# A change to a kernel

A Trainium2 kernel in Tile. Each change is traced through the code before it is run; then its result is given, and at the end why.

## The inputs

From the reference program:

~~~python
D_MODEL = 1024
BATCH = 1
SEQ = 1024
DEPTH = 2
MIX_WIDTH = D_MODEL
A_HEADS = 4
A_HEAD_DIM = MIX_WIDTH // 2 // A_HEADS
A_WIDTH = A_HEADS * A_HEAD_DIM
B_HEADS = 4
B_HEAD_DIM = MIX_WIDTH // 2 // B_HEADS
B_WIDTH = B_HEADS * B_HEAD_DIM
IN_AB = A_WIDTH + 2 * B_WIDTH
CONV_WIDTH = 31
POOL_WINDOWS = (2, 4, 8, 16)
C_GROUPS = len(POOL_WINDOWS)
C_GROUP_DIM = D_MODEL // C_GROUPS
D_FF = int(math.ceil((8 * D_MODEL / 3) / 256) * 256)
N_EVEN = (DEPTH + 1) // 2
N_ODD = DEPTH // 2
RMS_EPS = 1e-6
LN_EPS = 1e-5
kernel_name = "hybrid_fnet_conformer_poolformer_encoder"
_drawn_inputs = setup_inputs
def setup_inputs(seed: int = 0) -> dict:
    key = jax.random.key(seed)
    ks = jax.random.split(key, 20)
    f32 = jnp.float32
    nrm = lambda k, shape, fan_in: jax.random.normal(k, shape, f32) * (fan_in ** -0.5)
    gain = lambda k, shape: 1.0 + 0.05 * jax.random.normal(k, shape, f32)
    return {
        "x": jax.random.normal(ks[0], (BATCH, SEQ, D_MODEL), f32),
        "norm_mix_g": gain(ks[1], (DEPTH, D_MODEL)),
        "norm_ffn_g": gain(ks[2], (DEPTH, D_MODEL)),
        "w_in_ab": nrm(ks[3], (N_EVEN, D_MODEL, IN_AB), D_MODEL),
        "fnet_map": nrm(ks[4], (N_EVEN, A_HEADS, A_HEAD_DIM, A_HEAD_DIM), A_HEAD_DIM),
        "conv_w": nrm(ks[5], (N_EVEN, CONV_WIDTH, B_WIDTH), CONV_WIDTH),
        "conv_b": 0.02 * jax.random.normal(ks[6], (N_EVEN, B_WIDTH), f32),
        "conv_ln_g": gain(ks[7], (N_EVEN, B_WIDTH)),
        "conv_ln_b": 0.02 * jax.random.normal(ks[8], (N_EVEN, B_WIDTH), f32),
        "w_out_ab": nrm(ks[9], (N_EVEN, MIX_WIDTH, D_MODEL), MIX_WIDTH),
        "pool_map": nrm(ks[10], (N_ODD, C_GROUPS, C_GROUP_DIM, C_GROUP_DIM), C_GROUP_DIM),
        "pool_scale": 1.0 + 0.1 * jax.random.normal(ks[11], (N_ODD, D_MODEL), f32),
        "ffn_w_gate": nrm(ks[12], (DEPTH, D_MODEL, D_FF), D_MODEL),
        "ffn_w_up": nrm(ks[13], (DEPTH, D_MODEL, D_FF), D_MODEL),
        "ffn_w_down": nrm(ks[14], (DEPTH, D_FF, D_MODEL), D_FF),
        "final_g": gain(ks[15], (D_MODEL,)),
    }
def setup_inputs(seed=0):
    import zlib
    import numpy as np
    out = dict(_drawn_inputs(seed))
    spreads = {}
    factors = {'conv_b': 3.744, 'conv_ln_b': 7.314}
    for name, (base, spread) in spreads.items():
        noise = np.random.default_rng([zlib.crc32(name.encode()), seed]).standard_normal(out[name].shape)
        drawn = base * np.exp(spread * noise) if base else spread * noise
        out[name] = __import__('jax').numpy.asarray(drawn.astype(out[name].dtype))
    for name, factor in factors.items():
        out[name] = (out[name] * factor).astype(out[name].dtype)
    return out
~~~

## The kernel

This version passes the check below.

~~~python
import math
from contextlib import ExitStack
import numpy as np
import concourse.bass as bass
import concourse.tile as tile
from concourse import mybir
from concourse._compat import with_exitstack
F32 = mybir.dt.float32
F32R = mybir.dt.float32r
AF = mybir.ActivationFunctionType
ALU = mybir.AluOpType
PSUM = bass.MemoryType.PSUM
P = 128
S = 1024
D = 1024
KD = D // P
FF = 2816
NF = FF // P
TH = 512
TAPS = 31
PAD = TAPS // 2
UW = S + 2 * PAD
GROUPS = [4, 4, 4, 4, 4, 2]
WINDOWS = (2, 4, 8, 16)
RMS_EPS = 1e-6
LN_EPS = 1e-5
HALVES = (slice(0, TH), slice(TH, S))
V_MIX, V_FFN, V_FIN, V_CB, V_LG, V_LB, V_PS = 0, 16, 32, 40, 44, 48, 52
NV = 60
@with_exitstack
def trunk(ctx: ExitStack, tc: tile.TileContext, xT, vecs, cw, w_in, w_out, fmap, pmap,
          wg, wu, wd, cen_m, dft_h, dft_l, seq_h, seq_l, out):
    nc = tc.nc
    const = ctx.enter_context(tc.tile_pool(name="const", bufs=1))
    psum = ctx.enter_context(tc.tile_pool(name="psum", bufs=1, space=PSUM))
    arena = ctx.enter_context(tc.tile_pool(name="arena", bufs=1))
    def big(name, dt=F32, shape=(P, 1024)):
        return arena.tile(list(shape), dt, tag="big", name=name, bufs=30)
    def wide(name, cols=UW, dt=F32):
        return arena.tile([P, cols], dt, tag="wide", name=name, bufs=4)
    def half(name, dt=F32):
        return arena.tile([P, TH], dt, tag="half", name=name, bufs=14)
    def bank():
        return psum.tile([P, TH], F32, tag="ps", name="ps", bufs=6)
    TT = nc.vector.tensor_tensor
    STT = nc.vector.scalar_tensor_tensor
    vec = const.tile([P, NV], F32, name="vec")
    nc.scalar.dma_start(vec, vecs)
    cwt = const.tile([P, 4, TAPS], F32, name="cwt")
    nc.scalar.dma_start(cwt, cw)
    ones = const.tile([P, P], F32, name="ones")
    nc.vector.memset(ones, 1.0 / P)
    onesd = const.tile([P, P], F32, name="onesd")
    nc.vector.memset(onesd, 1.0 / D)
    cen = const.tile([P, P], F32, name="cen")
    nc.scalar.dma_start(cen, cen_m)
    eps = const.tile([P, 2], F32, name="eps")
    nc.vector.memset(eps[:, 0:1], RMS_EPS)
    nc.vector.memset(eps[:, 1:2], LN_EPS)
    gneg = const.tile([P, NV], F32, name="gneg")
    nc.vector.tensor_scalar(out=gneg, in0=vec, scalar1=-0.5, scalar2=None, op0=ALU.mult)
    def split(hi, lo, src, eng=None):
        nc.scalar.copy(hi, src)
        (eng or nc.vector).tensor_tensor(out=lo, in0=src, in1=hi.bitcast(F32), op=ALU.subtract)
    def mm3(ps, lhs, rhs, start, stop):
        (lh, ll), (rh, rl) = lhs, rhs
        nc.tensor.matmul(ps, lh, rh, start=start, stop=False)
        nc.tensor.matmul(ps, lh, rl, start=False, stop=False)
        nc.tensor.matmul(ps, ll, rh, start=False, stop=stop)
    def load_w(src, cols=1024, eng=None):
        raw = arena.tile([P, 1024], F32, tag="raw", name="raw", bufs=3)
        nc.sync.dma_start(raw[:, :cols], src)
        wh = arena.tile([P, 1024], F32R, tag="w", name="wh", bufs=6)
        wl = arena.tile([P, 1024], F32R, tag="w", name="wl", bufs=6)
        split(wh[:, :cols], wl[:, :cols], raw[:, :cols], eng)
        return wh, wl
    def wslice(w, i):
        return w[0][:, i * P:(i + 1) * P], w[1][:, i * P:(i + 1) * P]
    def rsqrt2(ps, e):
        y, v = half("y"), half("v")
        nc.scalar.activation(y, ps, AF.Abs_reciprocal_sqrt, bias=eps[:, e:e + 1])
        STT(out=v, in0=ps, scalar=(RMS_EPS, LN_EPS)[e], in1=y, op0=ALU.add, op1=ALU.mult)
        TT(out=v, in0=v, in1=y, op=ALU.mult)
        STT(out=v, in0=v, scalar=-3.0, in1=y, op0=ALU.add, op1=ALU.mult)
        return v
    def sq_acc(acc, src, first):
        if first:
            nc.scalar.activation(acc, src, AF.Square)
        else:
            sq = half("sq")
            nc.scalar.activation(sq, src, AF.Square)
            TT(out=acc, in0=acc, in1=sq, op=ALU.add)
    def inv_from(acc):
        ps = bank()
        nc.tensor.matmul(ps, onesd, acc, start=True, stop=True)
        return rsqrt2(ps, 0)
    def inv_rms(xs, t):
        acc = half("acc")
        for k in range(KD):
            sq_acc(acc, xs[k][:, HALVES[t]], k == 0)
        return inv_from(acc)
    gx_h = [big(f"gxh{k}", F32R) for k in range(KD)]
    gx_l = [big(f"gxl{k}", F32R) for k in range(KD)]
    def load_x(t):
        hs = HALVES[t]
        acc = half("acc")
        for k in range(KD):
            xin = half("xin")
            nc.sync.dma_start(xin, xT[k][:, hs])
            g = gneg[:, V_MIX + k:V_MIX + k + 1]
            nc.scalar.activation(gx_h[k][:, hs], xin, AF.Copy, scale=g)
            STT(out=gx_l[k][:, hs], in0=xin, scalar=g, in1=gx_h[k][:, hs].bitcast(F32),
                op0=ALU.mult, op1=ALU.subtract)
            sq_acc(acc, xin, k == 0)
        return inv_from(acc)
    def in_w(m):
        return load_w(w_in[m])
    def in_mm(w, t):
        ps = bank()
        for k in range(KD):
            mm3(ps, wslice(w, k), (gx_h[k][:, HALVES[t]], gx_l[k][:, HALVES[t]]), k == 0, k == KD - 1)
        return ps
    invs = [None, None]
    us = [wide(f"u{c}") for c in range(4)]
    for u in us:
        nc.gpsimd.memset(u[:, 0:PAD], 0.0)
        nc.gpsimd.memset(u[:, PAD + S:UW], 0.0)
    def vg(c, t, wv, wgt):
        pv, pg = in_mm(wv, t), in_mm(wgt, t)
        vt, g = half("vt"), half("g")
        TT(out=vt, in0=pv, in1=invs[t], op=ALU.mult)
        TT(out=g, in0=pg, in1=invs[t], op=ALU.mult)
        nc.scalar.activation(g, g, AF.Sigmoid)
        TT(out=us[c][:, PAD + t * TH:PAD + (t + 1) * TH], in0=vt, in1=g, op=ALU.mult)
    wv = in_w(4)
    invs[0] = load_x(0)
    wgt = in_w(8)
    vg(0, 0, wv, wgt)
    invs[1] = load_x(1)
    vg(0, 1, wv, wgt)
    for c in range(1, 4):
        w1 = in_w(4 + c), in_w(8 + c)
        for t in range(2):
            vg(c, t, *w1)
    df_hl = half("df_hl", F32R)
    df_h, df_l = df_hl[:, 0:2 * P], df_hl[:, 2 * P:4 * P]
    nc.gpsimd.dma_start(df_h, dft_h)
    nc.gpsimd.dma_start(df_l, dft_l)
    fm_h, fm_l = load_w(fmap, 512)
    tb_h = [big(f"tbh{i}", F32R, (P, 2, 4, P)) for i in range(2)]
    tb_l = [big(f"tbl{i}", F32R, (P, 2, 4, P)) for i in range(2)]
    for i in range(2):
        ps = bank()
        mm3(ps, (df_h[:, i * P:(i + 1) * P], df_l[:, i * P:(i + 1) * P]),
            (fm_h[:, :512], fm_l[:, :512]), True, True)
        psv = ps.rearrange("p (h e) -> p h e", h=4)
        for hh in range(2):
            pv = psv[:, 2 * hh:2 * hh + 2, :]
            nc.scalar.copy(tb_h[hh][:, :, i, :], pv)
            TT(out=tb_l[hh][:, :, i, :], in0=pv, in1=tb_h[hh][:, :, i, :].bitcast(F32), op=ALU.subtract)
    for dst in tb_h + tb_l:
        nc.vector.tensor_scalar(out=dst[:, :, 2:4, :], in0=dst[:, :, 0:2, :].bitcast(F32),
                                scalar1=-1.0, scalar2=None, op0=ALU.mult)
    sq_h, sq_l = [None] * 4, [None] * 4
    def load_seq(c):
        sq_h[c], sq_l[c] = big(f"sqh{c}", F32R), big(f"sql{c}", F32R)
        nc.gpsimd.dma_start(sq_h[c], seq_h[c])
        nc.gpsimd.dma_start(sq_l[c], seq_l[c])
    load_seq(0)
    load_seq(1)
    z_h, z_l = [], []
    for h in range(4):
        w = in_w(h)
        at = big("at")
        for t in range(2):
            TT(out=at[:, HALVES[t]], in0=in_mm(w, t), in1=invs[t], op=ALU.mult)
        zs = half("zs")
        z_h.append(big("zh", F32R))
        z_l.append(big("zl", F32R))
        q = [at[:, a * 256:(a + 1) * 256] for a in range(4)]
        z0, z1 = zs[:, 0:256], zs[:, 256:512]
        TT(out=z0, in0=q[0], in1=q[2], op=ALU.add)
        TT(out=z1, in0=q[1], in1=q[3], op=ALU.add)
        TT(out=q[0], in0=q[0], in1=q[2], op=ALU.subtract)
        TT(out=q[1], in0=q[1], in1=q[3], op=ALU.subtract)
        TT(out=q[2], in0=z0, in1=z1, op=ALU.add)
        TT(out=q[3], in0=z0, in1=z1, op=ALU.subtract)
        split(z_h[h], z_l[h], at)
    load_seq(2)
    load_seq(3)
    PLAN = ([(2, 1)], [(0, 1), (1, 2)], [(3, 1)], [(0, 1), (1, 0)])
    yb_h = [big(f"ybh{k}", F32R) for k in range(4)] + [None] * 4
    yb_l = [big(f"ybl{k}", F32R) for k in range(4)] + [None] * 4
    for cp in range(2):
        for h in range(4):
            yv_h = yb_h[h].rearrange("p (d c) -> p c d", c=4)
            yv_l = yb_l[h].rearrange("p (d c) -> p c d", c=4)
            wcs = []
            for c in (2 * cp, 2 * cp + 1):
                ps = bank()
                psv = ps.rearrange("p (j n) -> p j n", j=2)
                for j in range(2):
                    n = len(PLAN[c])
                    for i, (zi, tb) in enumerate(PLAN[c]):
                        o = zi * 256 + j * P
                        rhs = tuple(tt[h // 2][:, h % 2, tb:tb + 2, :].rearrange("p a e -> p (a e)")
                                    for tt in (tb_h, tb_l))
                        mm3(psv[:, j, :], (z_h[h][:, o:o + P], z_l[h][:, o:o + P]), rhs, i == 0, i == n - 1)
                wh, wl = half("wch", F32R), half("wcl", F32R)
                nc.scalar.copy(wh, ps)
                TT(out=wl, in0=ps, in1=wh.bitcast(F32), op=ALU.subtract)
                wcs.append((wh, wl))
            ps = bank()
            psv = ps.rearrange("p (c n) -> p c n", c=2)
            for ci, (wh, wl) in enumerate(wcs):
                c = 2 * cp + ci
                n = 0
                for j in range(2):
                    for r in range(2):
                        o = (j * 2 + r) * P
                        g = (r * 2 + j) * 256
                        mm3(psv[:, ci, :], (wh[:, o:o + P], wl[:, o:o + P]),
                            (sq_h[c][:, g:g + 256], sq_l[c][:, g:g + 256]), n == 0, n == 3)
                        n += 1
            nc.scalar.copy(yv_h[:, 2 * cp:2 * cp + 2, :], psv)
            TT(out=yv_l[:, 2 * cp:2 * cp + 2, :], in0=psv,
               in1=yv_h[:, 2 * cp:2 * cp + 2, :].bitcast(F32), op=ALU.subtract)
    xs = [big(f"x{k}") for k in range(KD)]
    for k in range(KD):
        nc.sync.dma_start(xs[k], xT[k])
    def op_one(hf, w, m, t):
        ks = range(4 * hf, 4 * hf + 4)
        ps = bank()
        for k in ks:
            mm3(ps, wslice(w, (k % 4) * 2 + m % 2),
                (yb_h[k][:, HALVES[t]], yb_l[k][:, HALVES[t]]), k == ks[0], k == ks[-1])
        TT(out=xs[m][:, HALVES[t]], in0=ps, in1=xs[m][:, HALVES[t]], op=ALU.add)
    for mp in range(4):
        w = load_w(w_out[mp])
        for m in (2 * mp, 2 * mp + 1):
            for t in range(2):
                op_one(0, w, m, t)
    def conv_dve(c):
        acc = psum.tile([P, S], F32, tag="acc", name="acc", bufs=1)
        cv = []
        for i in range(TAPS - 1):
            wv = cwt[:, c, i:i + 1]
            src = us[c][:, i:i + S]
            if i == 0:
                nc.vector.tensor_scalar(out=acc, in0=src, scalar1=wv,
                                        scalar2=vec[:, V_CB + c:V_CB + c + 1],
                                        op0=ALU.mult, op1=ALU.add)
            else:
                STT(out=acc, in0=src, scalar=wv, in1=acc, op0=ALU.mult, op1=ALU.add)
        for t in range(2):
            cv.append(half("cv"))
            o = TAPS - 1 + t * TH
            STT(out=cv[t], in0=us[c][:, o:o + TH], scalar=cwt[:, c, TAPS - 1:TAPS],
                in1=acc[:, HALVES[t]], op0=ALU.mult, op1=ALU.add)
        return cv
    def conv_pool(c):
        cv = []
        for t in range(2):
            a = half("cv")
            cv.append(a)
            for i in range(TAPS):
                wv = cwt[:, c, i:i + 1]
                src = us[c][:, i + t * TH:i + (t + 1) * TH]
                if i == 0:
                    nc.scalar.activation(a, src, AF.Identity, scale=wv, bias=vec[:, V_CB + c:V_CB + c + 1])
                else:
                    pr = arena.tile([P, TH], F32, tag="pr", name="pr", bufs=2)
                    nc.scalar.activation(pr, src, AF.Copy, scale=wv)
                    nc.gpsimd.tensor_tensor(out=a, in0=a, in1=pr, op=ALU.add)
        return cv
    def conv_ln(c, cv):
        yb_h[4 + c], yb_l[4 + c] = big(f"ybh{4 + c}", F32R), big(f"ybl{4 + c}", F32R)
        for t in range(2):
            hs = HALVES[t]
            ps = bank()
            nc.tensor.matmul(ps, cen, cv[t], start=True, stop=True)
            sq = half("sq")
            nc.scalar.activation(sq, ps, AF.Square)
            ps2 = bank()
            nc.tensor.matmul(ps2, ones, sq, start=True, stop=True)
            rs = rsqrt2(ps2, 1)
            TT(out=rs, in0=ps, in1=rs, op=ALU.mult)
            sv = half("sv")
            nc.scalar.activation(sv, rs, AF.Silu, bias=vec[:, V_LB + c:V_LB + c + 1],
                                 scale=gneg[:, V_LG + c:V_LG + c + 1])
            split(yb_h[4 + c][:, hs], yb_l[4 + c][:, hs], sv)
    cvs = [conv_pool(0)] + [None] * 3
    for c in range(1, 4):
        cvs[c] = conv_dve(c)
        conv_ln(c, cvs[c])
        if c == 1:
            conv_ln(0, cvs[0])
    for t in range(2):
        for mp in range(4):
            w = load_w(w_out[4 + mp])
            for m in (2 * mp, 2 * mp + 1):
                op_one(1, w, m, t)
    def ffn(layer):
        h_h = [big(f"hh{k}", F32R) for k in range(KD)]
        h_l = [big(f"hl{k}", F32R) for k in range(KD)]
        gcol = V_FFN + 8 * layer
        for t in range(2):
            inv = inv_rms(xs, t)
            for k in range(KD):
                hf = half("hf")
                STT(out=hf, in0=xs[k][:, HALVES[t]], scalar=gneg[:, gcol + k:gcol + k + 1],
                    in1=inv, op0=ALU.mult, op1=ALU.mult)
                split(h_h[k][:, HALVES[t]], h_l[k][:, HALVES[t]], hf)
        acts = {}
        def gate_up(f):
            g_w = load_w(wg[layer, f])
            u_w = load_w(wu[layer, f])
            alloc = wide if f % 4 == 0 else big
            a_h, a_l = alloc("ah", dt=F32R), alloc("al", dt=F32R)
            acts[f] = (a_h, a_l)
            for t in range(2):
                hs = HALVES[t]
                pg, pu = bank(), bank()
                for ps, w in ((pg, g_w), (pu, u_w)):
                    for k in range(KD):
                        mm3(ps, wslice(w, k), (h_h[k][:, hs], h_l[k][:, hs]), k == 0, k == KD - 1)
                s = half("s")
                nc.scalar.activation(s, pg, AF.Silu)
                TT(out=s, in0=pu, in1=s, op=ALU.mult)
                split(a_h[:, hs], a_l[:, hs], s)
        offs = [sum(GROUPS[:i]) for i in range(len(GROUPS))]
        def down(gi):
            gk = GROUPS[gi]
            base = offs[gi] * P * D
            def wload(mp):
                n = P * gk * 256
                src = wd[layer, base + mp * n:base + (mp + 1) * n].rearrange("(p q) -> p q", p=P)
                return load_w(src, gk * 256)
            def one(w, m, t):
                hs = HALVES[t]
                ps = bank()
                for i in range(gk):
                    a_h, a_l = acts[offs[gi] + i]
                    mm3(ps, wslice(w, i * 2 + m % 2), (a_h[:, hs], a_l[:, hs]), i == 0, i == gk - 1)
                TT(out=xs[m][:, hs], in0=ps, in1=xs[m][:, hs], op=ALU.add)
            if gi == len(GROUPS) - 1:
                for t in range(2):
                    for mp in range(4):
                        w = wload(mp)
                        for m in (2 * mp, 2 * mp + 1):
                            one(w, m, t)
            else:
                for mp in range(4):
                    w = wload(mp)
                    for m in (2 * mp, 2 * mp + 1):
                        for t in range(2):
                            one(w, m, t)
        ends = {offs[i] + GROUPS[i] - 1: i for i in range(len(GROUPS))}
        for f in range(NF):
            gate_up(f)
            if f - 1 in ends:
                down(ends[f - 1])
        down(len(GROUPS) - 1)
    ffn(0)
    invs = [inv_rms(xs, t) for t in range(2)]
    M = 8
    HW = S + 2 * M
    for g, w in enumerate(WINDOWS):
        pw = load_w(pmap[g], 512)
        pairs = []
        for kk in range(2):
            k = 2 * g + kk
            hp = wide("hp", HW)
            nc.gpsimd.memset(hp[:, 0:M], 0.0)
            nc.gpsimd.memset(hp[:, M + S:HW], 0.0)
            for t in range(2):
                STT(out=hp[:, M + t * TH:M + (t + 1) * TH], in0=xs[k][:, HALVES[t]],
                    scalar=gneg[:, V_MIX + 8 + k:V_MIX + 8 + k + 1], in1=invs[t],
                    op0=ALU.mult, op1=ALU.mult)
            cur, width, step = hp, HW, 1
            while step < w:
                nxt = wide("pw", HW)
                width -= step
                TT(out=nxt[:, 0:width], in0=cur[:, 0:width], in1=cur[:, step:step + width], op=ALU.add)
                cur, step = nxt, 2 * step
            off = M - w // 2
            d = big("pd")
            hv = hp[:, M:M + S]
            STT(out=d, in0=cur[:, off:off + S], scalar=1.0 / w, in1=hv, op0=ALU.mult, op1=ALU.subtract)
            for pos in list(range(w // 2)) + list(range(S - w // 2 + 1, S)):
                cnt = min(pos + w // 2, S) - max(pos - w // 2, 0)
                STT(out=d[:, pos:pos + 1], in0=cur[:, off + pos:off + pos + 1], scalar=1.0 / cnt,
                    in1=hv[:, pos:pos + 1], op0=ALU.mult, op1=ALU.subtract)
            dh, dl = big("dh", F32R), big("dl", F32R)
            split(dh, dl, d)
            pairs.append((dh, dl))
        for mi in range(2):
            m = 2 * g + mi
            for t in range(2):
                hs = HALVES[t]
                ps = bank()
                for kk in range(2):
                    mm3(ps, wslice(pw, kk * 2 + mi), (pairs[kk][0][:, hs], pairs[kk][1][:, hs]),
                        kk == 0, kk == 1)
                STT(out=xs[m][:, hs], in0=ps, scalar=vec[:, V_PS + m:V_PS + m + 1], in1=xs[m][:, hs],
                    op0=ALU.mult, op1=ALU.add)
    ffn(1)
    for t in range(2):
        hs = HALVES[t]
        inv = inv_rms(xs, t)
        for k in range(KD):
            o = half("o")
            STT(out=o, in0=xs[k][:, hs], scalar=gneg[:, V_FIN + k:V_FIN + k + 1], in1=inv,
                op0=ALU.mult, op1=ALU.mult)
            nc.sync.dma_start(out[k][:, hs], o)
def _round_f32r(a):
    b = np.ascontiguousarray(a, np.float32).view(np.uint32).astype(np.uint64)
    b = (b + 0x7FF + ((b >> 12) & 1)) & 0xFFFFF000
    return b.astype(np.uint32).view(np.float32)
def _pair(a):
    hi = _round_f32r(a.astype(np.float32))
    return hi, (a.astype(np.float32) - hi).astype(np.float32)
def _tables():
    i = np.arange(P)
    ang = 2.0 * np.pi * np.outer(i, i) / P
    norm = 1.0 / math.sqrt(S * P)
    dft = np.concatenate([np.sin(ang), np.cos(ang)], 1)
    b = np.arange(256)
    d = np.arange(256)
    blocks = []
    for c in range(4):
        th = 2.0 * np.pi * ((np.outer(b, 4 * d + c)) % S) / S
        for fn in (np.cos, np.sin):
            m = fn(th) * norm
            for j in range(2):
                blocks.append(m[j * P:(j + 1) * P])
    seq = np.concatenate(blocks, 1).reshape(P, 4, 1024).transpose(1, 0, 2)
    return _pair(dft) + _pair(seq)
def _cols(v):
    return np.ascontiguousarray(v.reshape(-1, P).T)
def kernel(**inputs):
    import concourse.bacc as _bacc
    from concourse.bass_utils import run_bass_kernel_spmd as _run
    f = {k: np.ascontiguousarray(v) for k, v in inputs.items()}
    a = {}
    a["xT"] = np.ascontiguousarray(f["x"][0].T).reshape(KD, P, S)
    a["vecs"] = np.concatenate(
        [_cols(f["norm_mix_g"]), _cols(f["norm_ffn_g"]), _cols(f["final_g"]), _cols(f["conv_b"]),
         _cols(f["conv_ln_g"]), _cols(f["conv_ln_b"]), _cols(f["pool_scale"])], 1)
    a["cw"] = np.ascontiguousarray(f["conv_w"][0].reshape(TAPS, 4, P).transpose(2, 1, 0))
    def tiles(w, mw):
        k, m = w.shape
        return np.ascontiguousarray(
            w.reshape(k // P, P, m // mw, mw).transpose(2, 1, 0, 3)).reshape(m // mw, P, k // P * mw)
    a["w_in"] = tiles(f["w_in_ab"][0], P)
    wo = f["w_out_ab"][0]
    a["w_out"] = np.concatenate([tiles(wo[:512], 256), tiles(wo[512:], 256)], 0)
    a["fmap"] = np.ascontiguousarray(f["fnet_map"][0].transpose(1, 0, 2)).reshape(P, 512)
    a["pmap"] = np.stack([tiles(f["pool_map"][0, g], 256)[0] for g in range(4)])
    a["wg"] = np.stack([tiles(f["ffn_w_gate"][l], P) for l in range(2)])
    a["wu"] = np.stack([tiles(f["ffn_w_up"][l], P) for l in range(2)])
    wd = []
    for l in range(2):
        parts, o = [], 0
        for g in GROUPS:
            parts.append(tiles(f["ffn_w_down"][l, o * P:(o + g) * P], 256).reshape(-1))
            o += g
        wd.append(np.concatenate(parts))
    a["wd"] = np.stack(wd)
    a["cen"] = (np.eye(P) - 1.0 / P).astype(np.float32)
    a["dft_h"], a["dft_l"], a["seq_h"], a["seq_l"] = _tables()
    nc = _bacc.Bacc("TRN2", target_bir_lowering=False, num_devices=1)
    arrays, args = {}, []
    for name, v in a.items():
        v = np.ascontiguousarray(v)
        arrays[f"in_{name}"] = v
        args.append(nc.dram_tensor(f"in_{name}", v.shape, mybir.dt.from_np(v.dtype), kind="ExternalInput").ap())
    args.append(nc.dram_tensor("out_0", (KD, P, S), F32, kind="ExternalOutput").ap())
    with tile.TileContext(nc) as tc:
        trunk(tc, *args)
    r = _run(nc, [arrays], core_ids=[0])
    got = np.asarray(r.results[0]["out_0"]).reshape(D, S)
    return np.ascontiguousarray(got.T).reshape(1, S, D)
~~~

## The check

Each version is built for the chip and then run in the instruction-level simulator with its race detector on. The run must end, and the outputs must be finite and agree with the reference within bounds. A version can fail by a data race, a semaphore race, a deadlock, NaN or inf, wrong values, a read of memory that it has not written, or a refusal by the build. The simulator fills memory that was never written with NaN and refuses most reads of bytes that still belong to an earlier tile. Tile gives a tile its slot at its first write; tiles of one tag take their slots in the order in which the code first writes them, while other ready work may be reordered; a deadlock over slots is found when the kernel is built.

## Change 1, to the kernel above

~~~diff
--- before.py
+++ after.py
@@ -39,21 +39,23 @@
     def wide(name, cols=UW, dt=F32):
         return arena.tile([P, cols], dt, tag="wide", name=name, bufs=4)
     def half(name, dt=F32):
-        return arena.tile([P, TH], dt, tag="half", name=name, bufs=14)
-    def bank():
-        return psum.tile([P, TH], F32, tag="ps", name="ps", bufs=6)
+        return arena.tile([P, TH], dt, tag="half", name=name, bufs=8)
+    def small(name, dt=F32):
+        return arena.tile([P, TH], dt, tag="ln", name=name, bufs=4)
+    def bank(tag="ps"):
+        return psum.tile([P, TH], F32, tag=tag, name=tag, bufs=4 if tag == "ps" else 2)
     TT = nc.vector.tensor_tensor
     STT = nc.vector.scalar_tensor_tensor
     vec = const.tile([P, NV], F32, name="vec")
-    nc.scalar.dma_start(vec, vecs)
+    nc.gpsimd.dma_start(vec, vecs)
     cwt = const.tile([P, 4, TAPS], F32, name="cwt")
-    nc.scalar.dma_start(cwt, cw)
+    nc.gpsimd.dma_start(cwt, cw)
     ones = const.tile([P, P], F32, name="ones")
     nc.vector.memset(ones, 1.0 / P)
     onesd = const.tile([P, P], F32, name="onesd")
     nc.vector.memset(onesd, 1.0 / D)
     cen = const.tile([P, P], F32, name="cen")
-    nc.scalar.dma_start(cen, cen_m)
+    nc.gpsimd.dma_start(cen, cen_m)
     eps = const.tile([P, 2], F32, name="eps")
     nc.vector.memset(eps[:, 0:1], RMS_EPS)
     nc.vector.memset(eps[:, 1:2], LN_EPS)
@@ -67,17 +69,17 @@
         nc.tensor.matmul(ps, lh, rh, start=start, stop=False)
         nc.tensor.matmul(ps, lh, rl, start=False, stop=False)
         nc.tensor.matmul(ps, ll, rh, start=False, stop=stop)
-    def load_w(src, cols=1024, eng=None):
-        raw = arena.tile([P, 1024], F32, tag="raw", name="raw", bufs=3)
-        nc.sync.dma_start(raw[:, :cols], src)
+    def load_w(src, cols=1024, eng=None, q=nc.sync):
+        raw = arena.tile([P, 1024], F32, tag="raw", name="raw", bufs=2)
+        q.dma_start(raw[:, :cols], src)
         wh = arena.tile([P, 1024], F32R, tag="w", name="wh", bufs=6)
         wl = arena.tile([P, 1024], F32R, tag="w", name="wl", bufs=6)
         split(wh[:, :cols], wl[:, :cols], raw[:, :cols], eng)
         return wh, wl
     def wslice(w, i):
         return w[0][:, i * P:(i + 1) * P], w[1][:, i * P:(i + 1) * P]
-    def rsqrt2(ps, e):
-        y, v = half("y"), half("v")
+    def rsqrt2(ps, e, alloc):
+        y, v = alloc("y"), alloc("v")
         nc.scalar.activation(y, ps, AF.Abs_reciprocal_sqrt, bias=eps[:, e:e + 1])
         STT(out=v, in0=ps, scalar=(RMS_EPS, LN_EPS)[e], in1=y, op0=ALU.add, op1=ALU.mult)
         TT(out=v, in0=v, in1=y, op=ALU.mult)
@@ -93,7 +95,7 @@
     def inv_from(acc):
         ps = bank()
         nc.tensor.matmul(ps, onesd, acc, start=True, stop=True)
-        return rsqrt2(ps, 0)
+        return rsqrt2(ps, 0, half)
     def inv_rms(xs, t):
         acc = half("acc")
         for k in range(KD):
@@ -101,20 +103,25 @@
         return inv_from(acc)
     gx_h = [big(f"gxh{k}", F32R) for k in range(KD)]
     gx_l = [big(f"gxl{k}", F32R) for k in range(KD)]
-    def load_x(t):
+    xin = [big(f"xin{k}") for k in range(KD)]
+    def load_x(t, eng):
+        for k in range(KD):
+            eng.dma_start(xin[k][:, HALVES[t]], xT[k][:, HALVES[t]])
+        return [xin[k][:, HALVES[t]] for k in range(KD)]
+    def split_x(t, xin):
         hs = HALVES[t]
+        for k in range(KD):
+            g = gneg[:, V_MIX + k:V_MIX + k + 1]
+            nc.scalar.activation(gx_h[k][:, hs], xin[k], AF.Copy, scale=g)
+            STT(out=gx_l[k][:, hs], in0=xin[k], scalar=g, in1=gx_h[k][:, hs].bitcast(F32),
+                op0=ALU.mult, op1=ALU.subtract)
+    def acc_x(xin):
         acc = half("acc")
         for k in range(KD):
-            xin = half("xin")
-            nc.sync.dma_start(xin, xT[k][:, hs])
-            g = gneg[:, V_MIX + k:V_MIX + k + 1]
-            nc.scalar.activation(gx_h[k][:, hs], xin, AF.Copy, scale=g)
-            STT(out=gx_l[k][:, hs], in0=xin, scalar=g, in1=gx_h[k][:, hs].bitcast(F32),
-                op0=ALU.mult, op1=ALU.subtract)
-            sq_acc(acc, xin, k == 0)
-        return inv_from(acc)
-    def in_w(m):
-        return load_w(w_in[m])
+            sq_acc(acc, xin[k], k == 0)
+        return acc
+    def in_w(m, q=nc.sync):
+        return load_w(w_in[m], q=q)
     def in_mm(w, t):
         ps = bank()
         for k in range(KD):
@@ -126,18 +133,29 @@
         nc.gpsimd.memset(u[:, 0:PAD], 0.0)
         nc.gpsimd.memset(u[:, PAD + S:UW], 0.0)
     def vg(c, t, wv, wgt):
-        pv, pg = in_mm(wv, t), in_mm(wgt, t)
+        vg_evac(c, t, in_mm(wv, t), in_mm(wgt, t))
+    def vg_evac(c, t, pv, pg):
         vt, g = half("vt"), half("g")
         TT(out=vt, in0=pv, in1=invs[t], op=ALU.mult)
         TT(out=g, in0=pg, in1=invs[t], op=ALU.mult)
         nc.scalar.activation(g, g, AF.Sigmoid)
         TT(out=us[c][:, PAD + t * TH:PAD + (t + 1) * TH], in0=vt, in1=g, op=ALU.mult)
-    wv = in_w(4)
-    invs[0] = load_x(0)
-    wgt = in_w(8)
-    vg(0, 0, wv, wgt)
-    invs[1] = load_x(1)
-    vg(0, 1, wv, wgt)
+    xin0 = load_x(0, nc.sync)
+    wv = in_w(4, nc.scalar)
+    split_x(0, xin0)
+    pv = [in_mm(wv, 0)]
+    wgt = in_w(8, nc.scalar)
+    xin1 = load_x(1, nc.sync)
+    pg = [in_mm(wgt, 0)]
+    acc = acc_x(xin0)
+    split_x(1, xin1)
+    invs[0] = inv_from(acc)
+    pv.append(in_mm(wv, 1))
+    acc = acc_x(xin1)
+    pg.append(in_mm(wgt, 1))
+    invs[1] = inv_from(acc)
+    for t in range(2):
+        vg_evac(0, t, pv[t], pg[t])
     for c in range(1, 4):
         w1 = in_w(4 + c), in_w(8 + c)
         for t in range(2):
@@ -253,7 +271,7 @@
             else:
                 STT(out=acc, in0=src, scalar=wv, in1=acc, op0=ALU.mult, op1=ALU.add)
         for t in range(2):
-            cv.append(half("cv"))
+            cv.append(arena.tile([P, TH], F32, tag="cv", name="cv", bufs=4))
             o = TAPS - 1 + t * TH
             STT(out=cv[t], in0=us[c][:, o:o + TH], scalar=cwt[:, c, TAPS - 1:TAPS],
                 in1=acc[:, HALVES[t]], op0=ALU.mult, op1=ALU.add)
@@ -261,7 +279,7 @@
     def conv_pool(c):
         cv = []
         for t in range(2):
-            a = half("cv")
+            a = arena.tile([P, TH], F32, tag="cv", name="cv", bufs=4)
             cv.append(a)
             for i in range(TAPS):
                 wv = cwt[:, c, i:i + 1]
@@ -277,15 +295,15 @@
         yb_h[4 + c], yb_l[4 + c] = big(f"ybh{4 + c}", F32R), big(f"ybl{4 + c}", F32R)
         for t in range(2):
             hs = HALVES[t]
-            ps = bank()
+            ps = bank("lnp")
             nc.tensor.matmul(ps, cen, cv[t], start=True, stop=True)
-            sq = half("sq")
+            sq = small("sq")
             nc.scalar.activation(sq, ps, AF.Square)
-            ps2 = bank()
+            ps2 = bank("lnp")
             nc.tensor.matmul(ps2, ones, sq, start=True, stop=True)
-            rs = rsqrt2(ps2, 1)
+            rs = rsqrt2(ps2, 1, small)
             TT(out=rs, in0=ps, in1=rs, op=ALU.mult)
-            sv = half("sv")
+            sv = small("sv")
             nc.scalar.activation(sv, rs, AF.Silu, bias=vec[:, V_LB + c:V_LB + c + 1],
                                  scale=gneg[:, V_LG + c:V_LG + c + 1])
             split(yb_h[4 + c][:, hs], yb_l[4 + c][:, hs], sv)
~~~

### Trace

1. The hunks in order.
- `half` goes from 14 to 8 slots. New tag "ln" has 4 slots. PSUM tag "ps" goes from 6 to 4 slots, and new tag "lnp" has 2.
- The `vec`, `cwt` and `cen` loads move to the gpsimd queue.
- `raw` goes from 3 to 2 slots, and `load_w` takes a queue.
- `rsqrt2` takes an allocator, and `inv_from` passes `half`.
- `load_x` splits into `load_x`, `split_x` and `acc_x`. `xin` becomes eight `big` tiles.
- `vg_evac` splits out of `vg`, and the opening for c=0 is reordered.
- `cv` moves to its own tag with 4 slots.
- `conv_ln` uses "lnp" and "ln".

2. PSUM space. A `[P, TH]` fp32 tile is 512×4 = 2 KiB, one bank. `acc` at `[P, S]` is 4 KiB, two banks. Before: 6+2 = 8 banks. After: 4+2+2 = 8. The Trainium skill, "PSUM — Partial Sum Buffer", gives 8 banks per partition, so this fits exactly.

3. SBUF space, in bytes per partition.
- Before: `half` 14×2048 = 28672 and `raw` 3×4096 = 12288, together 40960.
- After: `half` 16384, "ln" 8192, "cv" 8192, `raw` 8192, together 40960.
- The tags `big`, `wide`, `w` and `pr` keep their sizes, and `xin` lives inside `big`. The total equals that of the passing version.

4. The moved DMAs. `vec`, `cwt` and `cen` are plain fp32 DRAM-to-SBUF copies, legal from GpSimd. `q=nc.scalar` copies fp32 into `raw` with no cast, legal from ACT. The readers (among them `gneg`, the convolution taps, the `cen` matmul) touch the same tiles, so Tile's read-after-write tracking covers them.

5. The `big` count in the opening. `gx_h` 8 + `gx_l` 8 + `xin` 8 = 24 of 30. `xin[k]` is last read in `acc_x(xin1)`, whose `acc` and `sq` are `half` tiles and need no `big` slot. Both halves of each `xin[k]` are written by `load_x(0, ...)` and `load_x(1, ...)` before `split_x` and `acc_x` read them. This tag has room.

6. The "ps" tag in the new opening. The `bank()` calls, in the order of their first writes:
- B1: `pv = [in_mm(wv, 0)]`
- B2: `pg = [in_mm(wgt, 0)]`
- B3: `invs[0] = inv_from(acc)`
- B4: `pv.append(in_mm(wv, 1))`
- B5: `pg.append(in_mm(wgt, 1))`
- B6: `invs[1] = inv_from(acc)`
- then `for t in range(2): vg_evac(0, t, pv[t], pg[t])`

The readers of each:
- B1 and B2 are read only in `vg_evac(0, 0, ...)`: `TT(out=vt, in0=pv, in1=invs[t], ...)` and `TT(out=g, in0=pg, in1=invs[t], ...)`, with t=0.
- B3 is read by the `activation(y, ps, ...)` and the first `STT` of `rsqrt2`.
- B4 and B5 are read in `vg_evac(0, 1, ...)`, which needs `invs[1]`, which comes from B6.

7. Slots by hand, with 4 available. B1 to B4 fill all four. B3 is released once `y` and `v` are written; these are `half` tiles written ahead of everything that follows. B5 takes the slot of B3. The live set is now B1, B2, B4, B5. B6 needs a fifth slot. B4 and B5 cannot be released, since their readers need `invs[1]`, which depends on B6. Only B1 or B2 can free a slot.

8. Can `vg_evac(0, 0, ...)` run ahead of B6? Its data is ready: B1, B2 and `invs[0]` all exist before B6, and ready work may be reordered. But the only reader of B1 is `TT(out=vt, ...)`, the first write of `vt = half("vt")`. The only reader of B2 is the first write of `g = half("g")`. Both tiles belong to tag "half".

9. The order of first writes in "half":
- `acc` (t=0) and its seven `sq`
- `y0`, `v0`
- `acc` (t=1) and its seven `sq`
- `y1`, `v1`, from `invs[1] = inv_from(acc)`
- `vt`, `g` for t=0
- `vt`, `g` for t=1

Tiles of one tag are first written in code order, so `vt` for t=0 comes after `y1` and `v1`. The first write of `y1` is `nc.scalar.activation(y, ps, AF.Abs_reciprocal_sqrt, ...)`, which reads `ps` = B6.

10. The cycle:
- B6's matmul `nc.tensor.matmul(ps, onesd, acc, ...)` waits for a "ps" slot.
- A slot opens only when B1 or B2 is released.
- B1 is released after the write of `vt`, and B2 after the write of `g`.
- `vt` and `g` wait in tag order behind `y1`.
- `y1` reads B6.

Free `half` slots do not break it. At that point only `v0` and `acc` (t=1) are held, so six of eight are empty; the block is the order, not the count. `inv_from` calls plain `bank()`, so the two "lnp" banks are out of its reach. Five "ps" tiles must be live together (B1, B2, B4, B5, B6) and four slots exist. The cycle holds on every schedule and is found when the kernel is built.

11. The rest of `half` at 8 slots.
- Fourier stage: `invs[0]`, `invs[1]` until the last `at`, `df_hl` until the `tb` matmuls, then `zs`, and four `wch`/`wcl` per h. That stays at or below 8.
- `ffn`: `acc`, `sq`, `y`, `v`, then `v` plus `hf`, then `s`.
- Pooling holds two `invs`.

None of these exceeds the count.

12. The rest of "ps" at 4.
- `vg` for c≥1 holds two banks that its own `vg_evac` frees.
- The Fourier stage copies each bank into `wh`/`wl` before the third is needed.
- `gate_up` holds `pg` and `pu`.

Each needs at most two banks live together.

13. "cv", "ln" and "lnp".
- `conv_pool(0)` takes 2 "cv" slots and `conv_dve(1)` takes 2. `conv_ln(1)` and `conv_ln(0)` free them through the `cen` matmuls before `conv_dve(2)` writes its `cv`.
- Per t, `conv_ln` holds `ps` and `ps2`, exactly the 2 "lnp" slots, freed by `TT(out=rs, in0=ps, ...)` and the `rsqrt2` reads.
- `sq`, `y`, `v`, `sv` make 4 "ln" tiles.

All three fit.

14. `raw` at 2. Each `raw` is freed by `split` into `wh`/`wl`. In the opening, `wv` and `wgt` hold 4 of the 6 "w" slots. The next pair is written later in the code and takes no part in the cycle of step 10.

15. Weighing. Space, operands and the new tags close. The slot cycle of steps 7 to 10 is certain, sits at the very start of the kernel, and is met at build time before any simulation. The forecast is a deadlock: `invs[1]` needs a fifth "ps" bank while four are pinned behind `half` tiles ordered after `y1`.

Verdict before the run: it deadlocks (chance of passing: 6 in 100).

### Result

The version deadlocked.

~~~text
DeadlockException: Deadlock detected!
Tile ps_329 (needed by I-330, InstMatmult from kernel.py::97) is waiting for a slot of tag 'ps' (without tag= or offset=, a tile's tag is its name) of pool 'psum' (bufs=4); all of that tag's slots are held by ps_145, ps_184, ps_256, ps_304.
Tile wh_481 (needed by I-483, InstTensorCopy from kernel.py::65) is waiting for a slot of tag 'w' of pool 'arena' (bufs=6); all of that tag's slots are held by wh_351, wh_357, wh_475, wl_352, wl_358, wl_476.
Tile raw_603 (needed by I-604, InstDMACopy from kernel.py::74) is waiting for a slot of tag 'raw' (without tag= or offset=, a tile's tag is its name) of pool 'arena' (bufs=2); all of that tag's slots are held by raw_479, raw_597.
If the tiles on a line above must be live at the same time, raise bufs= for their tag or give some of them another tag.
  line 497, in kernel: with tile.TileContext(nc) as tc:
~~~

## Trying a fix

Step 10 found this cycle. `ps_329` is its B6, and `ps_145`, `ps_184`, `ps_256` and `ps_304` are B1, B2, B4 and B5. The repair must place the first half's `vt` and `g` ahead of `y1`, so that B1 and B2 can leave.

~~~diff
--- before.py
+++ after.py
@@ -154,7 +154,7 @@
     acc = acc_x(xin1)
     pg.append(in_mm(wgt, 1))
+    vg_evac(0, 0, pv[0], pg[0])
     invs[1] = inv_from(acc)
-    for t in range(2):
-        vg_evac(0, t, pv[t], pg[t])
+    vg_evac(0, 1, pv[1], pg[1])
     for c in range(1, 4):
         w1 = in_w(4 + c), in_w(8 + c)
~~~

The first evacuation needs only B1, B2 and `invs[0]`, and its `half` tiles now precede `y1`, so B6 can take a freed bank. At `vt` and `g`, `half` holds at most four of eight tiles. Pool sizes stay the same. The remaining risk is a later fault: `zl` for h=2 is the 31st `big` tile until the h=3 matmuls free `gx`, but those need only two of four banks. A pass is likely. Chance of passing: 90 in 100.

The patched version passed the check.

The pass confirms that evacuating the first half before the second `inv_from` cures the deadlock; the patched version was not run on a chip. All slot counts of the change stay. Only the order differs: the two evacuations no longer both follow `invs[1]`, and `y1` now queues behind `vt` and `g` of t=0. The word "must" above is too strong: taking the bank of `inv_from` from the "lnp" tag would leave B1, B2, B4 and B5 as the only "ps" tiles of the opening and also break the cycle. The same call before `pv.append(in_mm(wv, 1))` would also keep `y1` behind them, but was not tried.

## Why change 1 failed

The rule that decides the case is in the check's description: tiles of one tag are first written in the order in which the code writes them. Ready data therefore does not let `vt` pass `y1`. Before the change, tag "ps" had six slots, enough for the whole opening, and each `vg(0, t, ...)` came before the next half's `load_x`, so no evacuation stood behind a later half's statistics.

On a chip. The build stops while the instructions are being ordered, so no program exists and nothing reaches a chip.

The trace in hindsight. Steps 7 to 10 decided it, and they hold: step 7 counted five "ps" tiles against four slots, and steps 8 and 9 closed the one way out, an early `vg_evac(0, 0, ...)`, by the write order of tag "half". The sums recount: 8 banks, 40960 bytes, 24 of 30 `big` slots in the opening. The patched version keeps the slot counts of steps 11 to 14, so its pass settles them for the build and the simulator. The message's lines on tags 'w' and 'raw' are no second fault: they name weights loaded for later channels, whose matmuls wait for "ps" banks behind B6.

To carry over. When a change cuts a tag's `bufs` or moves the last reads of its tiles later, list that tag's tiles in write order with their last readers and count how many must be live together. Before counting on an early release, check whether the reader's output tile is queued in its own tag behind a tile that needs the missing slot.
